# A change to a kernel

A Trainium2 kernel in Tile. Each change is traced through the code before it is run; then its result is given, and at the end why.

## The inputs

From the reference program:

~~~python
D_MODEL = 1024
BATCH = 1
SEQ = 2048
DEPTH = 1
DEC_BATCH = 8
DEC_SEQ = 1
PAST_LEN = 16384
PAGE_SIZE = 128
D_MIX = D_MODEL
D_S5 = D_MIX // 2
S5_CH = 16
S5_GROUPS = D_S5 // S5_CH
S5_STATE = 64
D_POOL = D_MIX - D_S5
POOL_WINDOWS = (2, 4, 8, 16)
N_POOL = len(POOL_WINDOWS)
POOL_CH = D_POOL // N_POOL
POOL_BUF = max(POOL_WINDOWS) - 1
D_FF = ((8 * D_MODEL // 3 + 127) // 128) * 128
CONV_W = 3
EPS = 1e-6
DT_MIN = 1e-3
DT_MAX = 1e-1
kernel_name = "hymba_s5_pool_convffn_step"
_drawn_inputs = setup_inputs
def setup_inputs(seed: int = 0) -> dict:
    key = jax.random.key(seed)
    ks = jax.random.split(key, 32)
    f32 = jnp.float32
    nrm = lambda k, s, sc: jax.random.normal(k, s, f32) * sc
    n_idx = jnp.arange(S5_STATE, dtype=f32)
    return {
        "x_prompt": nrm(ks[0], (BATCH, SEQ, D_MODEL), 1.0),
        "x_sample": nrm(ks[1], (DEC_BATCH, DEC_SEQ, D_MODEL), 1.0),
        "state_s5_re": nrm(ks[2], (DEPTH, DEC_BATCH, S5_GROUPS, S5_STATE), 0.3),
        "state_s5_im": nrm(ks[3], (DEPTH, DEC_BATCH, S5_GROUPS, S5_STATE), 0.3),
        "state_pool": nrm(ks[4], (DEPTH, DEC_BATCH, POOL_BUF, D_POOL), 1.0),
        "state_ffn_conv": nrm(ks[5], (DEPTH, DEC_BATCH, CONV_W - 1, 2 * D_FF), 1.0),
        "norm_mix_g": 1.0 + nrm(ks[6], (DEPTH, D_MODEL), 0.02),
        "w_in": nrm(ks[7], (DEPTH, D_MODEL, D_MIX), D_MODEL ** -0.5),
        "s5_a_re": -0.5 + nrm(ks[8], (DEPTH, S5_GROUPS, S5_STATE), 0.01),
        "s5_a_im": math.pi * n_idx + nrm(ks[9], (DEPTH, S5_GROUPS, S5_STATE), 0.01),
        "s5_log_dt": jax.random.uniform(ks[10], (DEPTH, S5_GROUPS), f32,
                                         math.log(DT_MIN), math.log(DT_MAX)),
        "s5_b_re": nrm(ks[11], (DEPTH, S5_GROUPS, S5_STATE, S5_CH), (2 * S5_CH) ** -0.5),
        "s5_b_im": nrm(ks[12], (DEPTH, S5_GROUPS, S5_STATE, S5_CH), (2 * S5_CH) ** -0.5),
        "s5_c_re": nrm(ks[13], (DEPTH, S5_GROUPS, S5_CH, S5_STATE), (2 * S5_STATE) ** -0.5),
        "s5_c_im": nrm(ks[14], (DEPTH, S5_GROUPS, S5_CH, S5_STATE), (2 * S5_STATE) ** -0.5),
        "s5_d": nrm(ks[15], (DEPTH, D_S5), 1.0),
        "s5_w_glu": nrm(ks[16], (DEPTH, D_S5, D_S5), D_S5 ** -0.5),
        "pool_w": nrm(ks[17], (DEPTH, N_POOL, POOL_CH, POOL_CH), POOL_CH ** -0.5),
        "pool_scale": 1.0 + nrm(ks[18], (DEPTH, D_POOL), 0.02),
        "w_out": nrm(ks[19], (DEPTH, D_MIX, D_MODEL), D_MIX ** -0.5),
        "norm_ffn_g": 1.0 + nrm(ks[20], (DEPTH, D_MODEL), 0.02),
        "ffn_w_up": nrm(ks[21], (DEPTH, D_MODEL, 2 * D_FF), D_MODEL ** -0.5),
        "ffn_conv_w": nrm(ks[22], (DEPTH, CONV_W, 2 * D_FF), CONV_W ** -0.5),
        "ffn_conv_b": nrm(ks[23], (DEPTH, 2 * D_FF), 0.02),
        "ffn_w_down": nrm(ks[24], (DEPTH, D_FF, D_MODEL), D_FF ** -0.5),
        "norm_final_g": 1.0 + nrm(ks[25], (D_MODEL,), 0.02),
    }
def setup_inputs(seed=0):
    import zlib
    import numpy as np
    out = dict(_drawn_inputs(seed))
    spreads = {}
    factors = {'norm_mix_g': 2.707,
     's5_a_re': 52.978,
     'pool_scale': 5.183,
     'norm_ffn_g': 9.559,
     'ffn_conv_b': 13.408,
     'norm_final_g': 21.176,
     's5_c_re': 6.534,
     's5_c_im': 6.32}
    for name, (base, spread) in spreads.items():
        noise = np.random.default_rng([zlib.crc32(name.encode()), seed]).standard_normal(out[name].shape)
        drawn = base * np.exp(spread * noise) if base else spread * noise
        out[name] = __import__('jax').numpy.asarray(drawn.astype(out[name].dtype))
    for name, factor in factors.items():
        out[name] = (out[name] * factor).astype(out[name].dtype)
    return out
~~~

## The kernel

This version passes the check below. Parts that the changes do not touch are left out, as marked.

~~~python
from contextlib import ExitStack
import numpy as np
import concourse.bacc as bacc
import concourse.bass as bass
import concourse.tile as tile
from concourse import mybir
from concourse.bass_utils import run_bass_kernel_spmd
F32 = mybir.dt.float32
F32R = mybir.dt.float32r
I32 = mybir.dt.int32
AF = mybir.ActivationFunctionType
ALU = mybir.AluOpType
AX = mybir.AxisListType
PSUM = bass.MemoryType.PSUM
DRAM = bass.MemoryType.DRAM
D = 1024
# ... lines 17 to 19 left out
G = 32
# ... lines 21 to 23 left out
HJ = NJ // 2
O_11, O_21, O_22, O_T1, O_T2, O_T3, O_T4 = range(7)
EPS = 1e-6
KT = D // 128
SUBS = [(0, 512), (512, 512), (1024, 512), (1536, 264), (1800, 256)]
HALVES = [[0, 1], [2, 3, 4]]
CSUBS = [(256 * i, 256) for i in range(6)] + [(1536, 264), (1800, 256)]
PARTS = [[0, 1], [2, 3], [4, 5], [6], [7]]
CW = 264
PLO = ()
UNITS = [(0, 256, 256), (512, 256, 256), (1024, 256, 256), (1536, 264, 256)]
WINDOWS = (2, 4, 8, 16)
C_G1, C_G2, C_GF, C_PS, C_CW, C_CB, C_N = 0, 8, 16, 24, 28, 28 + 132, 28 + 132 + 44
P_BX, P_BXS, P_CL, P_CLS, P_N = 96, 96 + 512, 96 + 1024, 96 + 1536, 96 + 2048
# ... lines 38 to 44 stand in the diff
    es = ExitStack()
    with es:
        dram = es.enter_context(tc.tile_pool(name="dram", bufs=1, space=DRAM))
        u_d = [[dram.tile([128, 8, 128], F32, name=f"u_d{m}_{h}") for h in range(2)] for m in range(4)]
        us_d = [dram.tile([128, NS], F32, name=f"us_d{m}") for m in range(4)]
        y_d = [[dram.tile([8, 128, 128], F32, name=f"y_d{m}_{h}") for h in range(2)] for m in range(4)]
        ys_d = [dram.tile([128, NS], F32, name=f"ys_d{m}") for m in range(4)]
        z_d = [dram.tile([4, 128, n], F32, name=f"z_d{i}") for i, (_, n) in enumerate(CSUBS)]
        x1_d = [dram.tile([KT, 128, n], F32, name=f"x1_d{i}") for i, (_, n) in enumerate(CSUBS)]
        xn_d = [dram.tile([KT, 128, n], F32, name=f"xn_d{i}") for i, (_, n) in enumerate(CSUBS)]
        op_d = [dram.tile([7, HJ, 128, n], F32, name=f"op_d{i}") for i, (_, n, _) in enumerate(UNITS)]
        x2_d = [dram.tile([4, 128, n], F32, name=f"x2_d{i}") for i, (_, n) in enumerate(CSUBS)]
        ops_d = [dram.tile([128, 4, OPW], F32, name=f"ops_d{q}") for q in range(8)]
        tab_d = [dram.tile([128, 2, 4, 128], F32, name=f"tab_d{q}") for q in range(8)]
        const = es.enter_context(tc.tile_pool(name="const", bufs=1))
        ones = const.tile([128, 128], F32, name="ones")
        P.memset(ones, 1.0)
        cst = const.tile([128, C_N], F32, name="cst")
        def col(c0, i):
            return cst[:, c0 + i:c0 + i + 1]
        ep = ExitStack()
        psA = ep.enter_context(tc.tile_pool(name="psA", bufs=3, space=PSUM))
        def split(hi, lo, src, eng=None):
            S.copy(out=hi, in_=src)
            (eng or V).tensor_tensor(out=lo, in0=src, in1=hi.bitcast(F32), op=ALU.subtract)
        def split_scaled(hi, lo, src, g):
            S.activation(out=hi, in_=src, func=AF.Copy, scale=g)
            V.scalar_tensor_tensor(out=lo, in0=src, scalar=g, in1=hi.bitcast(F32), op0=ALU.mult, op1=ALU.subtract)
        def mm3(ps, w, r):
            K = len(r)
            for k in range(K):
                wh, wl = w(k)
                rh, rl = r[k]
                T.matmul(ps, lhsT=wh, rhs=rh, start=k == 0, stop=False)
                T.matmul(ps, lhsT=wh, rhs=rl, start=False, stop=False)
                T.matmul(ps, lhsT=wl, rhs=rh, start=False, stop=k == K - 1)
        def load_w(pool, src, kk, tag, eng=None, bufs=None):
            raw = pool.tile([128, kk, 128], F32, tag=tag + "r", name=tag + "r")
            Y.dma_start(out=raw, in_=src)
            hi = pool.tile([128, kk, 128], F32R, tag=tag + "h", name=tag + "h", bufs=bufs)
            lo = pool.tile([128, kk, 128], F32R, tag=tag + "l", name=tag + "l", bufs=bufs)
            split(hi, lo, raw, eng)
            return lambda k: (hi[:, k, :], lo[:, k, :])
        misc = es.enter_context(tc.tile_pool(name="misc", bufs=2))
        psm = [ep.enter_context(tc.tile_pool(name="psM", bufs=1, space=PSUM, reuse_waits="tile"))]
        ident = const.tile([128, 128], F32, name="ident")
        def rstd_bcast(ssum, out, n):
            nb = (n + 127) // 128
            v = misc.tile([128, 8], F32, tag="rs_v", name="rs_v")
            s = misc.tile([128, 8], F32, tag="rs_s", name="rs_s")
            r = misc.tile([128, 8], F32, tag="rs_r", name="rs_r")
            v, s, r = v[:, :nb], s[:, :nb], r[:, :nb]
            V.tensor_scalar(out=v, in0=ssum, scalar1=1.0 / D, scalar2=EPS, op0=ALU.mult, op1=ALU.add)
            S.activation(out=s, in_=v, func=AF.Sqrt)
            V.reciprocal(out=r, in_=s)
            V.tensor_tensor(out=s, in0=r, in1=r, op=ALU.mult)
            V.tensor_tensor(out=s, in0=s, in1=v, op=ALU.mult)
# ... lines 102 to 110 left out
        def rstd_from(acc, out, n):
            nb = (n + 127) // 128
            ps = psm[0].tile([128, 512], F32, tag="ms", name="ps_st")
            if n % 128:
                V.memset(ps[:, 0:nb], 1.0)
            for b in range(nb):
                w = min(128, n - b * 128)
                T.matmul(ps[0:w, b:b + 1], lhsT=acc[:, b * 128:b * 128 + w], rhs=ones[:, 0:1], start=True, stop=True)
            rstd_bcast(ps[:, 0:nb], out, n)
        def y_load(ce, i):
            t0, n = CSUBS[i]
            last = i == len(CSUBS) - 1
            npt = n - NS if last else n
            half = t0 // 1024
            c0, ncn = (t0 - half * 1024) // 8, npt // 8
            out = []
            for m in range(4):
                yr = ce.tile([128, CW], F32, tag=f"yr{m}", name="yr")
                yh, yl = (ce.tile([128, CW], F32R, tag=f"y{x}{m}", name=f"y{x}") for x in "hl")
                Y.dma_start(out=yr[:, 0:npt].rearrange("p (t c) -> p t c", t=8),
                            in_=y_d[m][half][:, :, c0:c0 + ncn].rearrange("t p c -> p t c"))
                def nat(t):
                    return t[:, 0:npt].rearrange("p (c t) -> p c t", t=8)
                yv = yr[:, 0:npt].rearrange("p (t c) -> p c t", t=8)
                split(nat(yh), nat(yl), yv)
                if last:
                    Y.dma_start(out=yr[:, npt:n], in_=ys_d[m])
                    split(yh[:, npt:n], yl[:, npt:n], yr[:, npt:n])
                out.append((yh[:, :n], yl[:, :n], yr, yv))
            return out
        el = ExitStack()
        cA = el.enter_context(tc.tile_pool(name="cA", bufs=1))
        sp = el.enter_context(tc.tile_pool(name="sp", bufs=1, reuse_waits="tile"))
        epw = ExitStack()
        psW = epw.enter_context(tc.tile_pool(name="psW", bufs=1, space=PSUM, side="right"))
        ec = es.enter_context(ExitStack())
        with ExitStack() as er_:
            xp = er_.enter_context(tc.tile_pool(name="xp", bufs=2, side="right"))
            wp = er_.enter_context(tc.tile_pool(name="wp", bufs=2, side="right"))
            exa = ExitStack()
            xpa = exa.enter_context(tc.tile_pool(name="xpa", bufs=1))
            epar = ExitStack()
            par = epar.enter_context(tc.tile_pool(name="par", bufs=1))
# ... lines 154 to 158 left out
            def prep_x(i):
                t0, n = SUBS[i]
                tiles = []
                acc = xp.tile([128, 512], F32, tag="acc", name="acc", bufs=1)
                for k in range(KT):
# ... lines 164 to 168 left out
                    Y.dma_start(out=raw[:, :n], in_=a["xT"][k, :, t0:t0 + n])
                    if i < 4:
                        pool = xp if i % 2 else xpa
                        hi = pool.tile([128, 520], F32R, tag=f"xh{k}", name="xh", bufs=1)
                        lo = pool.tile([128, 520], F32R, tag=f"xl{k}", name="xl", bufs=1)
                        pair[k] = (hi, lo)
                    else:
                        hi, lo = (t[:, SUBS[3][1]:] for t in pair[k])
                    split_scaled(hi[:, :n], lo[:, :n], raw[:, :n], col(C_G1, k))
                    tiles.append((hi[:, :n], lo[:, :n]))
                    if k == 0:
                        S.activation(out=acc[:, :n], in_=raw[:, :n], func=AF.Square)
                    else:
                        sq = xp.tile([128, 512], F32, tag="sq", name="sq")
                        S.activation(out=sq[:, :n], in_=raw[:, :n], func=AF.Square)
                        P.tensor_tensor(out=acc[:, :n], in0=acc[:, :n], in1=sq[:, :n], op=ALU.add)
# ... lines 185 to 191 left out
                rstd_from(acc[:, :n], rs[:, :n], n)
                rst[i] = rs
            Y.dma_start(out=cst, in_=a["cst"])
            wts[0] = load_w(wp, a["w_in"][0], KT, "w")
# ... lines 196 to 206 left out
            def s5_params(par, tmp):
                prm = tmp.tile([128, P_CL], F32, name="prm")
# ... lines 209 to 217 left out
                def new(ring=False):
                    if ring:
                        return tmp.tile([128, 32], F32, name="qr", tag="qr", bufs=4)
                    cnt[0] += 1
                    return tmp.tile([128, 32], F32, name=f"q{cnt[0]}", tag=f"q{cnt[0]}")
# ... lines 223 to 243 left out
                def exp(x):
# ... lines 245 to 247 left out
                    r = stt(k, 2.12194440054690583e-4, r)
                    p = poly(r, [1 / 5040., 1 / 720., 1 / 120., 1 / 24., 1 / 6., 0.5, 1.0, 1.0])
                    e = ts(k, 127.0, 8388608.0, ALU.add, ALU.mult, ring=True)
                    ei = tmp.tile([128, 32], I32, name="ei")
                    V.tensor_copy(out=ei, in_=e)
                    return tt(p, ei.bitcast(F32), ALU.mult)
                dt = exp(ld)
                er = exp(tt(dt, ar, ALU.mult))
                PH = tmp.tile([128, 9, G], F32, name="PH")
                V.tensor_tensor(out=PH[:, 0, :], in0=dt, in1=ai, op=ALU.mult)
                for j in range(8):
                    V.tensor_scalar(out=PH[:, 1 + j, :], in0=PH[:, 0, :], scalar1=float(8 << j), scalar2=None, op0=ALU.mult)
                W9 = [128, 9, G]
                k9, r9, o9, s9, a9, b9 = (tmp.tile(W9, F32, name=f"n{x}") for x in "krosab")
                q9 = tmp.tile(W9, F32, name="nq")
                c9 = par.tile(W9, F32, name="nc")
                def ts9(o, x, m, b, op0=ALU.mult, op1=ALU.add):
                    V.tensor_scalar(out=o, in0=x, scalar1=m, scalar2=b, op0=op0, op1=op1)
                def st9(o, x, m, y, op0=ALU.mult, op1=ALU.add):
                    V.scalar_tensor_tensor(out=o, in0=x, scalar=m, in1=y, op0=op0, op1=op1)
                def rnd9(o, x, m):
                    ts9(o, x, m, 12582912.0)
                    ts9(o, o, 1.0, -12582912.0)
                def poly9(o, x, cs):
                    ts9(o, x, cs[0], cs[1])
                    for c_ in cs[2:]:
                        V.tensor_tensor(out=o, in0=o, in1=x, op=ALU.mult)
                        ts9(o, o, 1.0, c_)
                rnd9(k9, PH, 0.6366197723675814)
                st9(r9, k9, -1.5703125, PH)
                st9(r9, k9, -4.837512969970703125e-4, r9)
                st9(r9, k9, -7.54978995489188216e-8, r9)
                rnd9(q9, k9, 0.25)
                st9(q9, q9, -4.0, k9)
                V.tensor_tensor(out=a9, in0=r9, in1=r9, op=ALU.mult)
                poly9(c9, a9, [1 / 40320., -1 / 720., 1 / 24., -0.5, 1.0])
                poly9(s9, a9, [1 / 362880., -1 / 5040., 1 / 120., -1 / 6., 1.0])
                V.tensor_tensor(out=s9, in0=s9, in1=r9, op=ALU.mult)
                V.tensor_tensor(out=a9, in0=q9, in1=q9, op=ALU.mult)
                ts9(o9, a9, 1.0, None, ALU.is_equal, ALU.bypass)
                ts9(a9, a9, 4.0, None, ALU.is_equal, ALU.bypass)
                V.tensor_tensor(out=r9, in0=s9, in1=c9, op=ALU.subtract)
                V.tensor_tensor(out=r9, in0=r9, in1=o9, op=ALU.mult)
                V.tensor_tensor(out=c9, in0=c9, in1=r9, op=ALU.add)
                V.tensor_tensor(out=s9, in0=s9, in1=r9, op=ALU.subtract)
                st9(b9, q9, 1.0, a9, ALU.is_equal, ALU.add)
                ts9(b9, b9, -2.0, 1.0)
                V.tensor_tensor(out=c9, in0=c9, in1=b9, op=ALU.mult)
                st9(b9, q9, -1.0, a9, ALU.is_equal, ALU.add)
                ts9(b9, b9, -2.0, 1.0)
                V.tensor_tensor(out=s9, in0=s9, in1=b9, op=ALU.mult)
                c, s = c9[:, 0, :], s9[:, 0, :]
                V.tensor_scalar(out=q9, in0=s9, scalar1=sg, scalar2=None, op0=ALU.mult)
# ... lines 301 to 304 left out
                ta0 = tmp.tile([128, 2, G, 4], F32, name="ta0")
# ... lines 306 to 316 left out
                t4 = tmp.tile([128, 4, G], F32, name="t4")
                def cm(o, n, x):
# ... lines 319 to 321 left out
                    V.tensor_tensor(out=t4[:, :n], in0=xi_, in1=yi, op=ALU.mult)
                    V.tensor_tensor(out=PR[:, o:o + n, :], in0=xr_, in1=yr, op=ALU.mult)
                    V.tensor_tensor(out=PR[:, o:o + n, :], in0=PR[:, o:o + n, :], in1=t4[:, :n], op=ALU.subtract)
                    V.tensor_tensor(out=t4[:, :n], in0=xi_, in1=yr, op=ALU.mult)
                    V.tensor_tensor(out=PI[:, o:o + n, :], in0=xr_, in1=yi, op=ALU.mult)
                    V.tensor_tensor(out=PI[:, o:o + n, :], in0=PI[:, o:o + n, :], in1=t4[:, :n], op=ALU.add)
# ... lines 328 to 355 left out
                tb = tmp.tile([128, G, CH], F32, name="tb")
# ... lines 357 to 368 left out
            def s5_build(qd):
# ... lines 370 to 373 left out
                ops = sp.tile([128, 4, OPW], F32, tag="ops", name="ops", bufs=2)
# ... lines 375 to 384 left out
                Z = ops[:, :, 256:400].rearrange("p g (t h) -> p g t h", h=CH)
# ... lines 386 to 388 left out
                P.memset(ops[:, :, 128:256], 0.0)
# ... lines 390 to 393 left out
                S.copy(out=ops[:, :, 0:128], in_=ps)
                pk = psm[0].tile([128, 4, 128], F32, tag="ms", name="ps_kt")
                for i in range(4):
                    T.matmul(pk[0:16, i, :], lhsT=q["BX"][:, g0 + i, :], rhs=ops[:, i, 256:384], start=True, stop=True)
# ... lines 398 to 402 left out
                for s in range(8):
                    Y.dma_start(out=ops[s:128:8, :, 128 + s * 16:256], in_=kt[:, :, 0:128 - s * 16])
                Y.dma_start(out=ops_d[qd], in_=ops)
# ... lines 406 to 411 left out
                lds[0, qd] = [None, ops, tab]
# ... lines 413 to 417 left out
            def s5_load(half, qd):
                m, r0 = qd // 2, (qd % 2) * 64
                U = sp.tile([128, 4, 144], F32, tag="U", name="U", bufs=2)
# ... lines 421 to 430 left out
                ops = sp.tile([128, 4, OPW], F32, tag="ops", name="opsl", bufs=2)
                Y.dma_start(out=ops, in_=ops_d[qd])
                tab = sp.tile([128, 2, 4, 128], F32, tag="tab", name="tabl", bufs=2)
                Y.dma_start(out=tab, in_=tab_d[qd])
                lds[half, qd] = [U, ops, tab]
            def v4(x):
                return x.rearrange("p (b j) c -> p b j c", j=2)
            def s5_scan(half, qd):
                U, ops, tab = lds[half, qd]
# ... lines 440 to 450 left out
                for i in range(4):
                    T.matmul(w[:, i // 2, (i % 2) * 136:(i % 2) * 136 + n], lhsT=ops[:, i, 0:128], rhs=U[:, i, 8:8 + n],
# ... lines 453 to 476 left out
                H = sp.tile([128, 4, 137], F32, tag="H", name="H", bufs=2)
# ... lines 478 to 484 left out
                lds[half, qd].append(H)
            def s5_out(half, qd):
                U, ops, tab, H = lds.pop((half, qd))
# ... lines 488 to 492 left out
                for i in range(4):
                    yo = yps[:, i // 2, (i % 2) * 136:(i % 2) * 136 + n]
                    T.matmul(yo, lhsT=ops[:, i, 128:256], rhs=U[:, i, o:136], start=True, stop=False)
                    T.matmul(yo, lhsT=ops[:, i, 272:400], rhs=H[:, i, o:136], start=False, stop=True)
# ... lines 497 to 506 left out
            def pool_path(i, m, ps):
                t0, n = SUBS[i]
# ... lines 509 to 548 left out
            def pool_z(i, m, pl):
                t0, n = SUBS[i]
# ... lines 551 to 553 left out
                S.activation(out=zt[:, :n], in_=pz[:, :n], func=AF.Copy, scale=col(C_PS, m))
                o = 0
                for c in PARTS[i]:
                    w = CSUBS[c][1]
# ... lines 558 to 562 left out
            def unit(half, m, i, wt):
                t0, n = SUBS[i]
                x = len(spare)
                if 3 <= x < 7:
                    if x % 2:
                        spare.append(psW.tile([128, 2, 512], F32, tag="W" if x == 3 else "Yp", name="ps_sp"))
                    else:
                        spare.append(spare[-1])
                    ps = spare[-1][:, (x + 1) % 2, :]
                else:
                    spare.append(None)
                    ps = psA.tile([128, 512], F32, tag="mm", name="ps_in")
                mm3(ps[:, :n], wt, xr[i])
                if m >= 4:
                    pl = pool_path(i, m - 4, ps)
                    later.append(lambda: pool_z(i, m - 4, pl))
# ... lines 579 to 584 left out
                c0 = (t0 - half * 1024) // 8
# ... lines 586 to 598 left out
            def units(half, ms, subs=None, k=1):
                for m in ms:
                    if m not in wts:
                        wts[m] = load_w(wp, a["w_in"][m], KT, "w", P if half else V)
                for i in subs or HALVES[half]:
                    for m in ms:
# ... lines 605 to 608 left out
                        for _ in range(k):
                            back()
                if subs is None or subs[-1] == HALVES[half][-1]:
# ... lines 612 to 614 left out
            def back():
                if bg:
                    p = tc.cur_priority
                    tc.cur_priority = p + BGO
                    bg.pop(0)()
                    tc.cur_priority = p
            def s5_queue(half):
                out = []
                for q in range(10):
                    if q < 8:
                        out.append(lambda q=q: s5_load(half, q))
                    if 1 <= q < 9:
                        out.append(lambda q=q - 1: s5_scan(half, q))
                    if 2 <= q:
                        out.append(lambda q=q - 2: s5_out(half, q))
                return out
            wts[1] = load_w(wp, a["w_in"][1], KT, "w")
# ... lines 632 to 634 left out
            with tc.tile_pool(name="tmp", bufs=1) as tmp:
                s5_params(par, tmp)
            units(0, (2,))
            vp = er_.enter_context(tc.tile_pool(name="vp", bufs=1, side="right"))
            for q in range(10):
                if q < 8:
                    bg.append(lambda q=q: (s5_build(q), s5_load(0, q)))
                if 1 <= q < 9:
                    bg.append(lambda q=q - 1: s5_scan(0, q))
                if 2 <= q:
                    bg.append(lambda q=q - 2: s5_out(0, q))
# ... lines 646 to 655 left out
            while bg:
                back()
# ... lines 658 to 660 left out
            ce = ec.enter_context(tc.tile_pool(name="ce", bufs=1, reuse_waits="tile"))
            wg = []
            for e in range(4):
                raw = xp.tile([128, 4, 128], F32, tag="xraw", name="wgr", bufs=3)
                Y.dma_start(out=raw, in_=a["w_glu"][e])
                hi, lo = (ce.tile([128, 4, 128], F32R, name=f"wg{e}{x}") for x in "hl")
                split(hi, lo, raw, P)
                wg.append(lambda k, hi=hi, lo=lo: (hi[:, k, :], lo[:, k, :]))
            y0 = y_load(ce, 0)
# ... lines 670 to 672 left out
        def s5_end():
            while bg:
                back()
            Y.dma_start(out=a["st_p"], in_=hcar)
            sn = cA.tile([128, G, NS], F32, name="sn")
            sw = cA.tile([128, G], F32, name="sw")
            V.tensor_scalar(out=sw, in0=pwr["a1"][1], scalar1=pwr["sg"], scalar2=None, op0=ALU.mult)
            V.tensor_tensor(out=sn, in0=hs[:, 0], in1=pwr["a1"][0].unsqueeze(2).to_broadcast([128, G, NS]), op=ALU.mult)
            V.tensor_tensor(out=bus, in0=bus, in1=sn, op=ALU.add)
            V.tensor_tensor(out=sn, in0=hs[:, 1], in1=sw.unsqueeze(2).to_broadcast([128, G, NS]), op=ALU.mult)
            V.tensor_tensor(out=bus, in0=bus, in1=sn, op=ALU.add)
            Y.dma_start(out=a["st_s"], in_=bus)
        if True:
            cw = ec.enter_context(tc.tile_pool(name="cw", bufs=1, side="right", reuse_waits="tile"))
            c2 = ec.enter_context(tc.tile_pool(name="c2", bufs=1, side="right", reuse_waits="tile"))
            ecr = ExitStack()
            cr = ecr.enter_context(tc.tile_pool(name="cr", bufs=2, side="right", reuse_waits="tile"))
            def res_w(src, kk, tag, eng):
                raw = cr.tile([128, kk, 128], F32, tag="wr", name=tag + "r")
                Y.dma_start(out=raw, in_=src)
                hi = cw.tile([128, kk, 128], F32R, name=f"{tag}h")
                lo = cw.tile([128, kk, 128], F32R, name=f"{tag}l")
# ... lines 695 to 701 stand in the diff
                turn[0] += 1
                x = len(psC) > 1 and turn[0] % 7 > 2
                return psC[x].tile([128, 512], F32, tag="mm", name=name)
            def gate_in(i, y):
                t0, n = CSUBS[i]
                last = i == len(CSUBS) - 1
                npt = n - NS if last else n
                g = []
# ... lines 710 to 716 stand in the diff
                    ps = ps_c("ps_g")
                    mm3(ps[:, :n], wg[e], [t[:2] for t in y])
                    sg_ = ct("sg", bufs=2, pool=ce)
                    S.activation(out=sg_[:, :n], in_=ps[:, :n], func=AF.Sigmoid)
                    yr, yv = y[e][2:]
                    V.tensor_tensor(out=sg_[:, 0:npt].rearrange("p (c t) -> p c t", t=8),
# ... lines 723 to 735 stand in the diff
                    Y.dma_start(out=xt[:, :n], in_=a["xT"][d, :, t0:t0 + n])
                    ps = ps_c("ps_o")
                    mm3(ps[:, :n], lambda k: wo[d]((k + 4) % 8), g)
                    V.tensor_tensor(out=x1[:, d, :n], in0=ps[:, :n], in1=xt[:, :n], op=ALU.add)
# ... lines 740 to 750 stand in the diff
                for d in range(KT):
                    V.scalar_tensor_tensor(out=x1[:, d, :n], in0=x1[:, d, :n], scalar=col(C_G2, d), in1=rs[:, :n],
                                           op0=ALU.mult, op1=ALU.mult)
                Y.dma_start(out=xn_d[i].rearrange("k p n -> p k n"), in_=x1[:, :, :n])
            wo = []
            for d in range(8):
# ... lines 757 to 766 stand in the diff
                    psC.append(el.enter_context(tc.tile_pool(name="psC", bufs=4, space=PSUM, side="right")))
        ec.close()
        el.close()
        ep.close()
        with ExitStack() as eb:
            rp = eb.enter_context(tc.tile_pool(name="rp", bufs=10, reuse_waits="tile"))
            ha = eb.enter_context(tc.tile_pool(name="ha", bufs=1, reuse_waits="tile"))
            hc = eb.enter_context(tc.tile_pool(name="hc", bufs=1, reuse_waits="tile"))
            hp = eb.enter_context(tc.tile_pool(name="hp", bufs=1, reuse_waits="tile"))
            b2 = eb.enter_context(tc.tile_pool(name="b2", bufs=2, side="right", reuse_waits="tile"))
            b3 = eb.enter_context(tc.tile_pool(name="b3", bufs=2, side="right", reuse_waits="tile"))
            psB = [eb.enter_context(tc.tile_pool(name=f"psB{s_}", bufs=4, space=PSUM, side=s_, reuse_waits="tile"))
                   for s_ in ("right", "left")]
            def raw_tile():
                return rp.tile([128, 2 * 264], F32, tag="raw", name="raw")
            def tap(k, j):
                return cst[:, C_CW + k * 44 + j:C_CW + k * 44 + j + 1]
            def sample_base():
                sc = []
                for k in range(2):
                    r = raw_tile()[:, 0:2 * NJ * NS].rearrange("p (j n) -> p j n", n=NS)
                    Y.dma_start(out=r, in_=a["s_conv"][:, k])
                    sc.append(r)
                Y.dma_start(out=a["nc_s"][:, 0], in_=sc[1])
                def cb(c0):
                    return cst[:, c0:c0 + 44].unsqueeze(2).to_broadcast([128, 2 * NJ, NS])
                tb = raw_tile()[:, 0:2 * NJ * NS].rearrange("p (j n) -> p j n", n=NS)
                P.tensor_tensor(out=base, in0=sc[0], in1=cb(C_CW), op=ALU.mult)
                P.tensor_tensor(out=tb, in0=sc[1], in1=cb(C_CW + 44), op=ALU.mult)
                P.tensor_tensor(out=base, in0=base, in1=tb, op=ALU.add)
                P.tensor_tensor(out=base, in0=base, in1=cb(C_CB), op=ALU.add)
            def prep_h(i, s):
                _, n, n2 = UNITS[i]
                ops = {}
                for o in ("11", "t2", "t1", "t3", "21", "22", "t4"):
                    ops[o] = [(hp if s else b2 if o == "t4" else hc if o in ("21", "22") else ha).tile([128, 4, 264 if s else 256], F32R, tag=f"b{o}{x}{s}",
                                                                         name=f"b{o}{x}{s}", bufs=1)[:, :, :n] for x in "hl"]
                for q in range(2):
                    def ld(c, k0, m):
                        r = raw_tile()[:, 0:2 * n].rearrange("p (k c) -> p k c", k=2)
                        if m < n:
                            P.memset(r[:, :, m:n], 0.0)
                        Y.dma_start(out=r[:, :, :m], in_=xn_d[c][k0:k0 + 2].rearrange("k p n -> p k n"))
                        return r
                    def sp2(o, src):
                        hi, lo = ops[o]
                        split(hi[:, 2 * q:2 * q + 2], lo[:, 2 * q:2 * q + 2], src, P if o == "t3" else V)
                    def sub(x, y, eng):
                        r = raw_tile()[:, 0:2 * n].rearrange("p (k c) -> p k c", k=2)
                        eng.tensor_tensor(out=r, in0=x, in1=y, op=ALU.subtract)
# ... lines 817 to 828 left out
                    sp2("21", r21)
                    sp2("22", r22)
                    t4 = sub(r21, t2, P)
                    sp2("t4", t4)
                return ops
            def prep_w(j):
                raws = {}
                for b, o in enumerate(("11", "21", "22", "12")):
                    r = raw_tile()[:, 0:512]
                    Y.dma_start(out=r, in_=a["w_up"][j, b])
                    raws[o] = r
                ops = {}
                def spw(o, src):
                    hi = b2.tile([128, 4, 128], F32R, tag="wh", name="wh", bufs=8)
                    lo = b2.tile([128, 4, 128], F32R, tag="wl", name="wl", bufs=8)
                    src = src.rearrange("p (k m) -> p k m", k=4)
                    split(hi, lo, src, P if o in PLO else V)
                    ops[o] = (hi, lo)
                def comb(x, y, op):
                    r = raw_tile()[:, 0:512]
                    P.tensor_tensor(out=r, in0=x, in1=y, op=op)
                    return r
                spw("11", raws["11"])
                s1 = comb(raws["21"], raws["22"], ALU.add)
                s2 = comb(s1, raws["11"], ALU.subtract)
                spw("s2", s2)
                spw("s1", s1)
                s3 = comb(raws["11"], raws["21"], ALU.subtract)
# ... lines 857 to 861 left out
                return ops
# ... lines 863 to 865 left out
            def unit_up(j, i, W, H):
                t0, n, n2 = UNITS[i]
# ... lines 868 to 870 left out
                hg, hv = (b2.tile([128, 2 + 520], F32, tag=f"hup{x}", name="hup") for x in "gv")
                for h, jj in ((hg, j), (hv, NJ + j)):
                    P.tensor_copy(out=h[:, 0:2], in_=hcr[:, jj, :])
                u2, u4 = (b2.tile([128, 264], F32, tag=t, name=t) for t in ("u2", "u4"))
                def prod(w, h):
                    ps = psB[w in ("12", "s4", "22")].tile([128, 512], F32, tag="mm", name="ps_u")[:, :n]
                    (wh, wl), (hh, hl) = W[w], H[h]
                    for k in range(4):
                        T.matmul(ps, lhsT=wh[:, k], rhs=hh[:, k], start=k == 0, stop=False)
                        T.matmul(ps, lhsT=wh[:, k], rhs=hl[:, k], start=False, stop=False)
                        T.matmul(ps, lhsT=wl[:, k], rhs=hh[:, k], start=False, stop=k == 3)
                    return ps
                def cp(ps, tag):
                    t = b2.tile([128, 264], F32, tag=tag, name=tag, bufs=2 if tag == "p1" else 1)[:, :n]
                    S.copy(out=t, in_=ps)
                    return t
                def add(eng, o, x, y, op=ALU.add):
                    m = o.shape[-1]
                    eng.tensor_tensor(out=o, in0=x[:, :m], in1=y[:, :m], op=op)
# ... lines 890 to 899 left out
                add(V, hv[:, 2:2 + n], prod("22", "t4"), u2)
                cv = []
                for h, jj in ((hg, j), (hv, NJ + j)):
                    t = (b2 if cv else b3).tile([128, 528], F32, tag="cv" + str(len(cv)), name="cv", bufs=2 if cv else 4)
                    S.activation(out=t[:, :npt], in_=h[:, 2:2 + npt], func=AF.Identity, scale=tap(2, jj), bias=col(C_CB, jj))
# ... lines 905 to 908 left out
                    cv.append(t)
# ... lines 910 to 925 left out
                ga, gb = gvs.pop(i), cv[0]
# ... lines 927 to 939 left out
            H = [prep_h(0, 0), None]
            for ps_ in range(2):
                edge = [(0, (0, 1)), (HJ, (0, 1))]
                mid = [(j, (0, 1)) for x in range(1, HJ - 1 + ps_) for j in (x, x + HJ)]
                end = [(HJ - 1, (0, 1)), (NJ - 1, (0,)), (NJ - 1, (1,))]
                for x, (j, ss) in enumerate(edge + mid + (end if ps_ == 0 else [])):
                    if not (ps_ == 0 and (j, ss) == end[2]):
                        W = prep_w(j)
                    if x == 0:
                        H[1] = prep_h(2 * ps_ + 1, 1)
                    for s in ss:
                        unit_up(j, 2 * ps_ + s, W, H[s])
                    if ps_ == 0 and x == 4:
                        sample_base()
                    if ps_ == 0 and (j, ss) == end[1]:
                        H[0] = prep_h(2, 0)
            Y.dma_start(out=a["nc_p"], in_=hps)
            Y.dma_start(out=a["nc_s"][:, 1], in_=hsn)
        with ExitStack() as ed:
            dA = ed.enter_context(tc.tile_pool(name="dA", bufs=2, reuse_waits="tile"))
            dB = ed.enter_context(tc.tile_pool(name="dB", bufs=2, reuse_waits="tile"))
            d2 = ed.enter_context(tc.tile_pool(name="d2", bufs=2, side="right", reuse_waits="tile"))
            psD = [ed.enter_context(tc.tile_pool(name="psD0", bufs=4, space=PSUM, side="right", reuse_waits="tile")),
                   ed.enter_context(tc.tile_pool(name="psD1", bufs=3, space=PSUM, reuse_waits="tile"))]
            psm[0] = ed.enter_context(tc.tile_pool(name="psM2", bufs=1, space=PSUM, reuse_waits="tile"))
# ... lines 965 to 969 left out
            def weights(op, p):
# ... lines 971 to 982 left out
                hi, lo = (ring(x, [128, HJ, 128], F32R, 1, 4) for x in ("wh", "wl"))
                split(hi, lo, r.rearrange("p (k m) -> p k m", k=HJ))
                return hi, lo
            def acts(op, i):
                n = UNITS[i][1]
                out = []
                for k0, k1 in ((0, 6), (6, HJ)):
                    K = k1 - k0
                    r = ring("br", [128, 6 * 264], F32, 2, 0)[:, 0:K * n].rearrange("p (k n) -> p k n", k=K)
                    Y.dma_start(out=r, in_=op_d[i][op, k0:k1].rearrange("k p n -> p k n"))
                    hi, lo = (ring(f"b{x}", [128, 6 * 264], F32R, 2, 2)[:, 0:K * n]
                              .rearrange("p (k n) -> p k n", k=K) for x in "hl")
                    split(hi, lo, r)
                    out += [(hi[:, k], lo[:, k]) for k in range(K)]
                return out
            first = (weights(0, 0), acts(O_11, 0))
            VU = [d2.tile([128, 4, 264], F32, tag=f"V{i}", name="V", bufs=1) for i in range(4)]
            U4 = [d2.tile([128, 4, 264], F32, tag=f"U{i}", name="U", bufs=1) for i in range(4)]
            ssq = [d2.tile([128, 264], F32, tag=f"ss{c}", name="ss", bufs=1) for c in range(8)]
            def residual(c, d, x):
                n = CSUBS[c][1]
                xt = d2.tile([128, 264], F32, tag="xt", name="xt1")[:, :n]
                Y.dma_start(out=xt, in_=x1_d[c][d])
# ... lines 1006 to 1008 left out
                else:
                    sq = d2.tile([128, 264], F32, tag="sq", name="sq")[:, :n]
                    S.activation(out=sq, in_=x, func=AF.Square)
                    P.tensor_tensor(out=ssq[c][:, :n], in0=ssq[c][:, :n], in1=sq, op=ALU.add)
            def final(c, top):
                t0, n = CSUBS[c]
                rs = d2.tile([128, 264], F32, tag="rs", name="rs")
                rstd_from(ssq[c][:, :n], rs[:, :n], n)
                low = d2.tile([128, 4, 264], F32, tag="low", name="low")
                Y.dma_start(out=low[:, :, :n], in_=x2_d[c].rearrange("k p n -> p k n"))
                for h, x in enumerate((low, top)):
                    for d in range(4):
                        V.scalar_tensor_tensor(out=x[:, d, :n], in0=x[:, d, :n], scalar=col(C_GF, 4 * h + d), in1=rs[:, :n],
                                               op0=ALU.mult, op1=ALU.mult)
                    Y.dma_start(out=a["yT"][4 * h:4 * h + 4, :, t0:t0 + n].rearrange("k p n -> p k n"), in_=x[:, :, :n])
# ... lines 1024 to 1028 left out
            for name, wop, bop in steps:
                W = {}
                for i, (t0, n, n2) in enumerate(UNITS):
# ... lines 1032 to 1035 left out
                    for p in range(4):
# ... lines 1037 to 1040 left out
                        wh, wl = W[p]
                        mm3(ps, lambda k: (wh[:, k], wl[:, k]), r)
# ... lines 1043 to 1045 left out
                        elif name in ("p2", "p3"):
                            c = 2 * i + (name == "p3")
                            m = CSUBS[c][1]
# ... lines 1049 to 1067 left out
def _tile_w(w, kk):
    k, m = w.shape
    return np.ascontiguousarray(w.reshape(kk, 128, m // 128, 128).transpose(2, 1, 0, 3))
def _cols(v):
    return v.reshape(-1, 128).T
def layout(i):
    f = {k: np.asarray(v) for k, v in i.items()}
    x = np.concatenate([f["x_prompt"][0], f["x_sample"][:, 0]], axis=0)
    o = {"xT": np.ascontiguousarray(x.T).reshape(KT, 128, TOK)}
    perm = np.arange(512).reshape(8, 4, 16).transpose(0, 2, 1).reshape(512)
    o["w_in"] = _tile_w(f["w_in"][0], KT)
    o["w_glu"] = _tile_w(f["s5_w_glu"][0][perm][:, perm], 4)
    o["pool_w"] = np.ascontiguousarray(f["pool_w"][0])
    o["w_out"] = _tile_w(np.concatenate([f["w_out"][0][:512][perm], f["w_out"][0][512:]]), KT)
    wu = _tile_w(f["ffn_w_up"][0], KT).reshape(2, NJ, 128, 2, 512)
# ... lines 1083 to 1097 left out
    hr, hi = (f[n][0].transpose(2, 1, 0) for n in ("state_s5_re", "state_s5_im"))
    o["s5h"] = np.ascontiguousarray(np.stack([np.concatenate([hr, hi]), np.concatenate([hi, hr])], axis=1))
# ... lines 1100 to 1106 left out
OUTS = {
    "yT": (KT, 128, TOK), "st_p": (128, G), "st_s": (128, G, NS), "np_p": (4, 128, 15), "np_s": (4, 128, NS, 15),
# ... lines 1109 to 1133 left out
~~~

## The check

Each version is built for the chip and then run in the instruction-level simulator with its race detector on. The run must end, and the outputs must be finite and agree with the reference within bounds. A version can fail by a data race, a semaphore race, a deadlock, NaN or inf, wrong values, a read of memory that it has not written, or a refusal by the build. The simulator fills memory that was never written with NaN and refuses most reads of bytes that still belong to an earlier tile. Tile gives a tile its slot at its first write; tiles of one tag take their slots in the order in which the code first writes them, while other ready work may be reordered; a deadlock over slots is found when the kernel is built.

## Change 1, to the kernel above

~~~diff
--- before.py
+++ after.py
@@ -38,7 +38,6 @@
 OPW = 400
 BGO = 50
 XHP = 1
-GHN = 7
 def build(tc, a):
     nc = tc.nc
     V, S, P, T, Y = nc.vector, nc.scalar, nc.gpsimd, nc.tensor, nc.sync
@@ -695,7 +694,7 @@
                 split(hi, lo, raw, eng)
                 return lambda k: (hi[:, k, :], lo[:, k, :])
             def ct(tag, dt=F32, bufs=1, pool=None):
-                return (pool or c2).tile([128, CW], dt, tag=tag, name=tag, bufs=bufs)
+                return (pool or c2).tile([128, 256 if pool is c3 else CW], dt, tag=tag, name=tag, bufs=bufs)
             psC = [psA]
             turn = [0]
             def ps_c(name):
@@ -710,7 +709,7 @@
                 for e in range(4):
                     zr = ct("zr", bufs=2)
                     Y.dma_start(out=zr[:, :n], in_=z_d[i][e])
-                    zh, zl = (ct(f"g{x}{4 + e}", F32R, pool=c3 if i % 2 and e < GHN - 4 else None) for x in "hl")
+                    zh, zl = (ct(f"g{x}{4 + e}", F32R, pool=c3 if i % 2 and e < 3 else None) for x in "hl")
                     split(zh[:, :n], zl[:, :n], zr[:, :n])
                     g.append((zh[:, :n], zl[:, :n]))
                 for e in range(4):
@@ -723,13 +722,14 @@
                                     in0=sg_[:, 0:npt].rearrange("p (c t) -> p c t", t=8), in1=yv, op=ALU.mult)
                     if last:
                         V.tensor_tensor(out=sg_[:, npt:n], in0=sg_[:, npt:n], in1=yr[:, npt:n], op=ALU.mult)
-                    gh, gl = (ct(f"g{x}{e}", F32R, pool=c3 if i % 2 and e < GHN else ce) for x in "hl")
+                    gh, gl = (ct(f"g{x}{e}", F32R, pool=c3 if i % 2 else ce) for x in "hl")
                     split(gh[:, :n], gl[:, :n], sg_[:, :n])
                     g.append((gh[:, :n], gl[:, :n]))
                 return g
-            def out_proj(i, g):
+            pend = []
+            def out_proj(i, g, nxt):
                 t0, n = CSUBS[i]
-                acc = ct("acc")
+                acc = ct("acc", bufs=2)
                 x1 = c2.tile([128, KT, CW], F32, tag="x1", name="x1", bufs=2)
                 for d in range(KT):
                     xt = ct("xt", bufs=2)
@@ -740,11 +740,23 @@
                     if d == 0:
                         S.activation(out=acc[:, :n], in_=x1[:, d, :n], func=AF.Square)
                     else:
-                        sq = ct("sq", bufs=2)
+                        sq = ct("sq", bufs=1)
                         S.activation(out=sq[:, :n], in_=x1[:, d, :n], func=AF.Square)
                         P.tensor_tensor(out=acc[:, :n], in0=acc[:, :n], in1=sq[:, :n], op=ALU.add)
                     if d % 2:
                         back()
+                    if d == 1:
+                        for f in pend:
+                            f()
+                        pend.clear()
+                    if d == 4:
+                        nxt()
+                if i == len(CSUBS) - 1:
+                    norm_out(i, x1, acc)
+                else:
+                    pend.append(lambda: norm_out(i, x1, acc))
+            def norm_out(i, x1, acc):
+                t0, n = CSUBS[i]
                 Y.dma_start(out=x1_d[i].rearrange("k p n -> p k n"), in_=x1[:, :, :n])
                 rs = ct("rs")
                 rstd_from(acc[:, :n], rs[:, :n], n)
@@ -757,10 +769,13 @@
                 wo.append(res_w(a["w_out"][d], KT, f"wo{d}", P if d % 2 else V))
             ecr.close()
             c3 = ec.enter_context(tc.tile_pool(name="c3", bufs=1, side="right", reuse_waits="tile"))
+            gates = {0: gate_in(0, y0)}
+            def gate_next(i):
+                if i < len(CSUBS):
+                    gates[i] = gate_in(i, y_load(ce, i))
+                back()
             for i in range(len(CSUBS)):
-                g = gate_in(i, y_load(ce, i) if i else y0)
-                back()
-                out_proj(i, g)
+                out_proj(i, gates.pop(i), lambda: gate_next(i + 1))
                 if i == 3:
                     s5_end()
                     epw.close()
~~~

### Trace

1. The diff in order.
 - `GHN` goes. It was 7, so the z tiles with `e < 3` use c3 for odd i as before.
 - `ct` gives c3 tiles 256 columns instead of 264.
 - The gate tiles `gh0..3`/`gl0..3` use c3 for odd i, otherwise ce.
 - `acc` gets bufs=2 and `sq` bufs=1, both in c2.
 - `out_proj` takes `nxt`, called at d == 4. The previous chunk's tail is deferred through `pend` to d == 1.
 - `norm_out` holds the old tail: the x1_d store, `rs`, `rstd_from`, the scaling of x1 and the xn_d store.
 - `gate_in(0, y0)` is called first, before the main loop. Chunk i+1's `y_load` and `gate_in` are then emitted inside `out_proj(i)`, and `s5_end()` stays after `out_proj(3)`.

2. Are 256 columns enough in c3? Odd chunks use c3: i = 1, 3, 5 have n = 256, and i = 7 is (1800, 256). The 264-wide chunk is i = 6, which is even. The name `c3` is evaluated inside every `ct` call, and the first such call is in `gate_in(0, y0)`, after `c3 = ec.enter_context(...)`. Both points close.

3. Space. The second `acc` adds 264·4 = 1056 bytes per partition and the dropped `sq` returns 1056. The 14 c3 tiles each shrink by 32 bytes, 448 in all. The total does not grow.

4. Does the early `gate_in(i+1)` overwrite gate tiles that `out_proj(i)` still reads at d = 5, 6, 7? `gh0..gh6` alternate between c3 and ce/c2, so chunk i+1 takes the slots of chunk i-1, whose projection is fully emitted by then. `gh7`/`gl7` (z, e = 3) live in c2 with bufs=1 for both parities. Their new first write must wait for the release, which covers every accessor of the old tile, including the matmuls of d = 5..7 emitted later.

5. Does that wait form a cycle? The matmuls of d = 5 need a `mm` PSUM slot after the four `ps_g` tiles of chunk i+1. Each `ps_g` needs `wg`, y(i+1), a slot of `sg` (bufs=2) and a `gh0..3` slot of the other parity; none needs the new `gh7`. `sg` frees after its own split, and `zr` for e = 3 only holds one of two `zr` slots. Other ready work may go ahead of the waiting split, so d = 5..7 can finish and release `gh7`. No cycle shows.

6. Is the deferred tail safe? `pend` holds `norm_out(i)` until d == 1 of `out_proj(i+1)`. x1 has bufs=2 and acc has bufs=2, so chunk i+1's tiles take the other slots. Chunk i+2's first x1 write follows `norm_out(i)` in the code and waits for its release. For i = 7, `norm_out(6)` runs at d == 1 and `norm_out(7)` directly at the end. The lambda binds i, x1 and acc of its own call. `sq` with one slot is square, add, release, in order. This closes.

7. Who writes the bytes that each `y_load` reads? `half = t0 // 1024`. Chunks 0..3 start at 0, 256, 512, 768, so they read `y_d[m][0]`; the half-0 outputs are drained by `while bg: back()` before `y0`. Chunk 4 starts at 1024: half = 1, c0 = 0, ncn = 32, and the DMA reads `y_d[m][1][:, :, 0:32]` for m = 0..3. Those bytes come from the half-1 `s5_out` items, run through `back()`.

8. Before the change, `y_load(ce, 4)` is emitted at the top of trip i = 4. Trip i = 3 ends with `s5_end()`, whose `while bg: back()` empties the queue, so every half-1 output is emitted before the read. After the change, trip i = 3 calls `out_proj(3, ...)`. At d == 4 `nxt()` runs `gate_next(4)`, and `y_load(ce, 4)` is emitted there. `s5_end()` follows only after `out_proj(3)` returns, so the guard now comes after the read.

9. Does the queue empty by then on its own? `s5_queue(1)` has 8 loads, 8 scans and 8 outputs, 24 items. `out_proj(i)` pops at d = 1 and 3, once inside `gate_next`, and at d = 5 and 7: five per trip. Trips 0..2 give 15. Trip 3 gives two more, at d = 1 and 3, so 17 pops precede `y_load(ce, 4)`. The `wo` loop in the diff pops nothing.

10. Which outputs are emitted after 17 pops of a full queue? q = 0 uses 1, q = 1 brings it to 3, and q = 2..5 bring it to 15, with outputs 0..3. Two more are load 6 and scan 5. Outputs 4..7 remain. An S5 block qd belongs to m = qd // 2, so `y_d[2][1]` and `y_d[3][1]` have no writer emitted when chunk 4 loads them.

11. Could earlier pops cover the gap? The line that appends `s5_queue(1)` and any pops before the loop are left out (among 646 to 672). The last output is item 24, so at least 7 early pops would be needed. The printed `while bg: back()` in `s5_end`, placed exactly between chunk 3 and the first half-1 chunk, serves a queue that still holds items there: the old loop made 20 pops by then, leaving 4 of 24.

12. What does the early read do? Tile draws dependencies from accesses traced so far. With no earlier write to `y_d[2][1]`, the load waits for none, and the later `s5_out` store becomes a write after a read. The load fetches DRAM bytes that no instruction has written, on every schedule. The memory is NaN-filled, and the NaN would go through the split and the gate matmuls if the read itself were let through. `ys_d` is read only for i = 7, after `s5_end()`, so it is not affected.

13. Weighing. The slot reuse of `gh7` and the deferred tail close. The fault met first is the load of half-1 y at chunk 4 ahead of its producers, certain on every schedule if the queue enters the loop full or nearly so. The forecast is a read of never-written DRAM; the remaining doubt is the unseen number of items popped before the loop.

Verdict before the run: it reads memory that it has not written, or goes out of bounds (chance of passing: 17 in 100).

### Result

The version produced NaN or inf.

~~~text
NonfiniteError: y_d2_1_74 has 32768 nan elements, 100%
~~~

## Trying a fix

Steps 8 to 12 found this: `y_d2_1_74` is `y_d[2][1]`, and 32768 = 8·128·32 is the slice `y_load(ce, 4)` reads. The half-1 queue must be drained before that load, while `s5_end` and the early gating for every chunk stay in place.

~~~diff
--- before.py
+++ after.py
@@ -773,4 +773,7 @@
             def gate_next(i):
                 if i < len(CSUBS):
+                    if i == 4:
+                        while bg:
+                            back()
                     gates[i] = gate_in(i, y_load(ce, i))
                 back()
~~~

All half-1 outputs are now emitted before `y_load(ce, 4)`, so its loads depend on their stores; chunks 5 to 7 follow. No tile or byte is added. The PSUM tiles of d = 5 to 7 in `out_proj(3)` now queue behind gates that wait for the S5 work, but no printed line makes that work wait on them. A second fault hidden behind the NaN, or a cycle through a left-out line, is the remaining risk. Chance of passing: 86 in 100.

The patched version passed the check.

The pass confirms that draining the queue before `y_load(ce, 4)` cures the fault, and that no slot deadlock or second fault was hidden in the simulated run; the patched version was not run on a chip. Chunk 4 loads all four `m`, so outputs 4 to 7 are all needed there and the drain emits no output that chunk 4 does not need. The later calls of `back()` in trip 3 find the queue empty. `s5_end()` can stay where it is.

## Why change 1 failed

The deciding rule comes from the language's dependency tracking together with the code's emission order: Tile orders a read only after writes already traced, so a store emitted later cannot feed it. Before the change, `s5_end()` at the end of trip 3 emptied the queue before chunk 4 was loaded.

A chip would be harmed too (not run): the load would take whatever the DRAM held, and the outputs would be computed from those bytes, not from this run's S5 outputs.

The trace in hindsight. Steps 8 to 10 decided it. Recounted: 24 items, 5 pops per trip, 20 pops in the old loop, 14 c3 tiles and 448 bytes all hold. The verdict differs from the run only in its label, since the unwritten bytes were reported as NaN and not as a refused read.

Step 11 rested on left-out lines. The result settles its doubt: a fully NaN load for m = 2 means that output 4, item 18 of the queue, had no store ahead of that load, so no early pops of half 1 had carried the queue past the 17. Step 5 argued from free reordering; the failing version reached simulation, so the build found no slot deadlock, and the patched version passed as well.

To carry over. When software pipelining moves a load earlier in the code, check that each of its producers in a deferred-work queue is still emitted before it, by a drain or by enough pops, counted up to the new position.
